# A change to a kernel

A Trainium2 kernel in Tile. Each change is traced through the code before it is run; then its result is given, and at the end why.

## The inputs

From the reference program:

~~~python
D_MODEL = 1024
BATCH = 1
SEQ = 512
DEPTH = 2
CHUNK = 64
Q_BLOCK = 128
D_MIX = D_MODEL
SSD_WIDTH = D_MIX // 2
SSD_HEAD_DIM = 64
SSD_HEADS = SSD_WIDTH // SSD_HEAD_DIM
SSD_GROUPS = 2
SSD_HPG = SSD_HEADS // SSD_GROUPS
SSD_STATE = 128
SSD_CONV = 4
SSD_CONV_DIM = SSD_WIDTH + 2 * SSD_GROUPS * SSD_STATE
SSD_IN = SSD_WIDTH + SSD_CONV_DIM + SSD_HEADS
FOX_WIDTH = D_MIX // 4
FOX_HEAD_DIM = 64
FOX_HEADS = FOX_WIDTH // FOX_HEAD_DIM
FOX_IN = 3 * FOX_WIDTH + FOX_HEADS
SCONV_WIDTH = D_MIX - SSD_WIDTH - FOX_WIDTH
SCONV_K = 3
SCONV_IN = 3 * SCONV_WIDTH
D_IN_PROJ = SSD_IN + FOX_IN + SCONV_IN
D_FF = 2816
ALPHA = (2 * DEPTH) ** 0.25
BETA = (8 * DEPTH) ** -0.25
LN_EPS = 1e-5
RMS_EPS = 1e-5
N_SUB = 3
kernel_name = "hybrid_ssd_fox_shortconv_macaron_deepnorm_adaln"
_first_inputs = setup_inputs
_narrow_inputs = setup_inputs
~~~

The reference program's inputs, by name, type and shape:

~~~text
x: float32 [1, 512, 1024]
c: float32 [1, 1024]
ln_in_g: float32 [1024]
ln_in_b: float32 [1024]
ada_w: float32 [2, 1024, 9216]
ada_b: float32 [2, 9216]
ffn1_w_in: float32 [2, 1024, 5632]
ffn1_w_out: float32 [2, 2816, 1024]
mix_w_in: float32 [2, 1024, 3084]
mix_w_out: float32 [2, 1024, 1024]
ssd_conv_w: float32 [2, 4, 1024]
ssd_conv_b: float32 [2, 1024]
ssd_dt_bias: float32 [2, 8]
ssd_a_log: float32 [2, 8]
ssd_d: float32 [2, 8]
ssd_norm_g: float32 [2, 512]
fox_f_bias: float32 [2, 4]
sconv_w: float32 [2, 3, 256]
ffn2_w_in: float32 [2, 1024, 5632]
ffn2_w_out: float32 [2, 2816, 1024]
ln_g: float32 [2, 3, 1024]
ln_b: float32 [2, 3, 1024]
~~~

## The kernel

This version passes the check below. Parts that the changes do not touch are left out, as marked.

~~~python
from contextlib import ExitStack
import concourse.bass as bass
import concourse.tile as tile
from concourse import mybir
from concourse._compat import with_exitstack
from concourse.masks import make_identity
F32 = mybir.dt.float32
F32R = mybir.dt.float32r
BF16 = mybir.dt.bfloat16
AF = mybir.ActivationFunctionType
ALU = mybir.AluOpType
AX = mybir.AxisListType
P = 128
D = 1024
T = 512
NT = T // P
KD = D // P
DFF = 2816
NPAIR = DFF // 256
DEPTH = 2
ALPHA = (2 * DEPTH) ** 0.25
LN_EPS = 1e-5
RMS_EPS = 1e-5
NEG = -1.0e30
NLONG = 15
NTMP = 9
NW = 5
NRAW = 9
GROUPS = (range(0, 3), range(3, 6), range(6, 8), range(8, NPAIR))
POS = 1
BPOS = 2
TICK = object()
CR = (1.0, 0.7)
C_Z, C_XS, C_B, C_C, C_DT = 0, 512, 1024, 1280, 1536
C_Q, C_K, C_V, C_F = 1544, 1800, 2056, 2312
C_SB, C_SC, C_SX = 2316, 2572, 2828
class InOrder:
    def __init__(self, tc, eng):
        self.tc, self.eng, self.prev, self.on = tc, eng, None, False
    def __getattr__(self, name):
        f = getattr(self.eng, name)
        def call(*a, **k):
            ins = f(*a, **k)
            if self.on:
                if self.prev is not None:
                    issue_after(self.tc, ins, self.prev)
                self.prev = ins
            return ins
        return call
def issue_after(tc, ins, prev):
    tc.add_manual_dep(ins.ins, prev.ins.name,
                      mybir.DependencyInfo(mybir.DependencyClass.NoSync, mybir.DependencyReason.DATA),
                      reason="issue order")
@with_exitstack
def trunk(ctx, tc, x, c, ln_in_g, ln_in_b, ada_w, ada_b, ffn1_w_in, ffn1_w_out,
          mix_w_in, mix_w_out, ssd_conv_w, ssd_conv_b, ssd_dt_bias, ssd_a_log,
          ssd_d, ssd_norm_g, fox_f_bias, sconv_w, ffn2_w_in, ffn2_w_out,
          ln_g, ln_b, out):
    nc = tc.nc
    pool, sp = nc.gpsimd, nc.sync
    pe, dve, act = (InOrder(tc, e) for e in (nc.tensor, nc.vector, nc.scalar))
    const = ctx.enter_context(tc.tile_pool(name="const", bufs=1))
    rawp = ctx.enter_context(tc.tile_pool(name="rawp", bufs=NRAW))
    sump = ctx.enter_context(tc.tile_pool(name="sump", bufs=6))
    whp = ctx.enter_context(tc.tile_pool(name="whp", bufs=NW))
    wlp = ctx.enter_context(tc.tile_pool(name="wlp", bufs=NW))
    lp = ctx.enter_context(tc.tile_pool(name="lp", bufs=NLONG))
    tp = ctx.enter_context(tc.tile_pool(name="tp", bufs=NTMP))
    hp = ctx.enter_context(tc.tile_pool(name="hp", bufs=1))
    sm = ctx.enter_context(tc.tile_pool(name="sm", bufs=3))
    psa = ctx.enter_context(tc.tile_pool(name="psa", bufs=8, space=bass.MemoryType.PSUM))
    def pa(shape, name):
        return psa.tile(shape, F32, tag="a", name=name)
    pb = pa
    def big(shape, dt, name):
        return sump.tile(shape, dt, tag="b", name=name)
    def raw4(shape, name, dt=F32):
        return rawp.tile(shape, dt, tag="q", name=name)
    def slot(shape, dt, name):
        return lp.tile(shape, dt, tag="s", name=name)
    def tmp(shape, name, dt=F32):
        return tp.tile(shape, dt, tag="t", name=name)
    def mm3(ps, lh, ll, rh, rl, first, last):
        pe.matmul(ps, ll, rh, start=first, stop=False)
        pe.matmul(ps, lh, rl, start=False, stop=False)
        mm_last[0] = pe.matmul(ps, lh, rh, start=False, stop=last)
    mm_last = [None]
    def after(ins, prev):
        if prev is not None:
            issue_after(tc, ins, prev)
    ident = const.tile([P, P], F32, name="ident")
    make_identity(nc, ident)
    ones = const.tile([P, P], F32, name="ones")
    pool.memset(ones, 1.0)
    mhalf = const.tile([P, 2], F32, name="mhalf")
    pool.memset(mhalf, -0.5)
    cT = const.tile([P, KD], F32, name="cT")
    xt = [const.tile([P, D], F32, name=f"x{t}") for t in range(NT)]
    def load_x(t):
        sp.dma_start(xt[t], x[0, t * P:(t + 1) * P, :])
    R_CW, R_CB, R_SW, R_NG, NROW = 72, 104, 112, 118, 122
    vT = [const.tile([P, NROW], F32, name=f"vT{l}") for l in range(DEPTH)]
    lnT = const.tile([P, 96], F32, name="lnT")
    firstT = const.tile([P, 32], F32, name="firstT")
    def rows_v(l):
        rows = slot([NROW, P], F32, f"rows{l}")
        act.dma_start(rows[0:72, :], ada_b[l].rearrange("(r p) -> r p", p=P))
        act.dma_start(rows[R_CW:R_CB, :], ssd_conv_w[l].rearrange("k (c p) -> (k c) p", p=P))
        act.dma_start(rows[R_CB:R_SW, :], ssd_conv_b[l].rearrange("(c p) -> c p", p=P))
        act.dma_start(rows[R_SW:R_NG, :], sconv_w[l].rearrange("k (c p) -> (k c) p", p=P))
        act.dma_start(rows[R_NG:NROW, :], ssd_norm_g[l].rearrange("(c p) -> c p", p=P))
        return rows
    def rows_ln():
        rows = slot([96, P], F32, "rowsl")
        act.dma_start(rows[0:48, :], ln_g.rearrange("l j (r p) -> (l j r) p", p=P))
        act.dma_start(rows[48:96, :], ln_b.rearrange("l j (r p) -> (l j r) p", p=P))
        return rows
    def rows_first():
        rows = slot([32, P], F32, "rowsf")
        sp.dma_start(rows[0:16, :], ada_b[0, 0:2 * D].rearrange("(r p) -> r p", p=P))
        sp.dma_start(rows[16:24, :], ln_in_g.rearrange("(r p) -> r p", p=P))
        sp.dma_start(rows[24:32, :], ln_in_b.rearrange("(r p) -> r p", p=P))
        return rows
    def columns(dst, rows):
        n = rows.shape[0]
        ps = pb([P, n], f"pv_{dst.tensor.name}")
        pe.transpose(ps, rows, ident[0:n, 0:n])
        dve.tensor_copy(dst, ps)
    identb = const.tile([P, P], BF16, name="identb")
    onesr = const.tile([P, P], F32R, name="onesr")
    upper = const.tile([P, P], F32, name="upper")
    slowr = const.tile([P, P], F32R, name="slowr")
    slow = const.tile([P, P], F32, name="slow")
    qb = const.tile([P, 2, 2, P], F32R, name="qb")
    negmb = const.tile([P, P], BF16, name="negmb")
    sgn12 = const.tile([P, 12], F32, name="sgn12")
    def masks():
        dve.tensor_copy(identb, ident)
        dve.tensor_copy(onesr, ones)
        pool.affine_select(upper, ones, pattern=[[1, P]], compare_op=ALU.is_ge, fill=0.0,
                           base=0, channel_multiplier=-1)
        pool.affine_select(slow, ones, pattern=[[-1, P]], compare_op=ALU.is_gt, fill=0.0,
                           base=0, channel_multiplier=1)
        dve.tensor_copy(slowr, slow)
        negm = tmp([P, P], "negm")
        pool.memset(negm, 0.0)
        for p in range(2):
            dve.tensor_copy(qb[:, :, p, :], negm[:, 0:2].unsqueeze(2).to_broadcast([P, 2, P]))
            for o in (64 - 64 * p, 96 - 64 * p):
                e = ident[o:o + 4, o:o + 4].rearrange("a (j p) -> a j p", p=2)[:, :, p]
                dve.tensor_copy(qb[o:o + 4, :, p, :], e.unsqueeze(2).to_broadcast([4, 2, P]))
        pool.affine_select(negm, negm, pattern=[[-1, P]], compare_op=ALU.is_ge, fill=NEG,
                           base=0, channel_multiplier=1)
        dve.tensor_copy(negmb, negm)
        pool.memset(sgn12[:, 0:4], -1.0)
        pool.memset(sgn12[:, 4:12], 1.0)
    bias12, na12, dbc = [], [], []
    def small_loads(l):
        b = const.tile([P, 12], F32, name=f"bias12{l}")
        sp.dma_start(b[:, 0:4], fox_f_bias[l].partition_broadcast(P))
        sp.dma_start(b[:, 4:12], ssd_dt_bias[l].partition_broadcast(P))
        bias12.append(b)
        na = const.tile([P, 12], F32, name=f"na12{l}")
        sp.dma_start(na[:, 4:12], ssd_a_log[l].partition_broadcast(P))
        pool.memset(na[:, 0:4], -1.0)
        na12.append(na)
        d = const.tile([P, 8], F32, name=f"dbc{l}")
        sp.dma_start(d, ssd_d[l].partition_broadcast(P))
        dbc.append(d)
    def neg_a():
        for na in na12:
            e = act.activation(na[:, 4:12], na[:, 4:12], AF.Exp)
            after(e, act_last[0])
            act_last[0] = e
            dve.tensor_scalar(na[:, 4:12], na[:, 4:12], -1.0, None, op0=ALU.mult)
    gates = {}
    aff = {}
    modA = [None] * 7
    modB = [None] * 7
    ln_done = [None]
    def ada_acc(l, col):
        w = ada_w[l].rearrange("(p k) f -> p k f", k=KD)
        acc = None
        for k in range(KD):
            raw = raw4([P, D], f"ra{l}_{col}_{k}")
            sp.dma_start(raw, w[:, k, col:col + D])
            act.activation(raw, raw, AF.Copy, scale=cT[:, k:k + 1])
            if k == 0:
                acc = raw
            else:
                pool.dma_start(acc, raw, accum_op=ALU.add)
            yield acc
        yield TICK
        yield acc
    def acc_split(acc):
        parts = []
        los = raw4([P, 2, 512], "gl", F32R)
        for h in range(2):
            hi, lo = tmp([P, 512], "gh", F32R), los[:, h]
            a = acc[:, h * 512:(h + 1) * 512]
            act.activation(hi, a, AF.Copy)
            dve.tensor_tensor(lo, a, hi.bitcast(F32), ALU.subtract)
            parts.append((hi, lo))
        return parts
    def acc_sum(ps, hi, lo):
        pe.matmul(ps, onesr, hi, start=True, stop=False)
        pe.matmul(ps, onesr, lo, start=False, stop=True)
    def new_mod(s):
        modA[s] = const.tile([P, KD], F32, name=f"modA{s}")
        modB[s] = const.tile([P, KD], F32, name=f"modB{s}")
    def mod_finish(s, a, b, psc, pss):
        l, j = divmod(s, 3)
        if s == 0:
            shift, scale, g, be = (firstT[:, r + a:r + b] for r in (0, 8, 16, 24))
        else:
            r = j * 24
            shift, scale = vT[l][:, r + a:r + b], vT[l][:, r + 8 + a:r + 8 + b]
            r = 8 * (s - 1)
            g, be = lnT[:, r + a:r + b], lnT[:, 48 + r + a:48 + r + b]
        sc, sh = modA[s][:, a:b], modB[s][:, a:b]
        mt = sm.tile([P, KD], F32, tag="mtmp", name="mtmp", bufs=2)[:, a:b]
        dve.scalar_tensor_tensor(sc, psc, 1.0, scale, op0=ALU.add, op1=ALU.add)
        dve.tensor_tensor(sh, pss, shift, ALU.add)
        dve.tensor_tensor(mt, sc, be, ALU.mult)
        dve.tensor_tensor(sh, sh, mt, ALU.add)
        dve.tensor_tensor(sc, sc, g, ALU.mult)
    def ada_ss(s):
        l, j = divmod(s, 3)
        new_mod(s)
        pres = []
        for which in (1, 0):
            acc = None
            for a in ada_acc(l, (j * 3 + which) * D):
                acc = acc if a is TICK else a
                yield a
            sums = sm.tile([P, KD], F32, tag=f"sums{which}", name=f"sums{which}", bufs=1)
            parts = acc_split(acc)
            yield TICK
            for h in range(2):
                ps = pb([P, 4, P], f"pm{s}_{which}_{h}")
                acc_sum(ps, *parts[h])
                dg = tmp([P, 4, P], "dg")
                dve.tensor_tensor(dg, ps, ident[:, None, :].to_broadcast([P, 4, P]), ALU.mult)
                dve.tensor_reduce(sums[:, h * 4:h * 4 + 4], dg, axis=AX.X, op=ALU.add)
            pres.append(sums)
        mod_finish(s, 0, KD, *pres)
    FIRST = ((0, 4), (4, 3), (7, 1))
    def ada_first(part, which):
        w = ada_w[0].rearrange("(p k) f -> p k f", k=KD)
        kk, nk = FIRST[part]
        n, nb = nk * P, ((2, 2), (1, 2), (8, 8))[part][which]
        c0 = which * D + kk * P
        raws = []
        for k in range(0, KD, nb):
            if part == 1 and which == 0:
                raw = slot([P, nb, n], F32, f"rf{part}_{which}_{k}")
            elif part > 0:
                raw = big([P, nb, n], F32, f"rf{part}_{which}_{k}")
            else:
                raw = (wlp, whp)[which].tile([P, nb, n], F32, tag=("wl", "wh")[which], name=f"rf{part}_{which}_{k}")
            sp.dma_start(raw, w[:, k:k + nb, c0:c0 + n])
            raws += [raw[:, i, :] for i in range(nb)]
        return raws
    def sum_first(part, raws):
        n = FIRST[part][1] * P
        acc = [None, None]
        for which in (1, 0):
            r = raws[(1 - which) * KD:(2 - which) * KD]
            a = acc[which] = tmp([P, n], f"af{part}_{which}")
            for k in range(KD):
                if k == 0:
                    dve.tensor_scalar(a, r[0], cT[:, 0:1], None, op0=ALU.mult)
                else:
                    dve.scalar_tensor_tensor(a, r[k], cT[:, k:k + 1], a, op0=ALU.mult, op1=ALU.add)
                yield acc
    def mod_first(part, acc):
        kk, nk = FIRST[part]
        ps = pb([P, 2, nk], f"pmf{part}")
        for which in (1, 0):
            for j in range(nk):
                pe.matmul(ps[:, which, j:j + 1], acc[which][:, j * P:(j + 1) * P], ones[:, 0:1],
                          start=True, stop=True)
        return lambda: mod_finish(0, kk, kk + nk, ps[:, 1], ps[:, 0])
    def ada_gate(s):
        l, j = divmod(s, 3)
        col = (j * 3 + 2) * D
        gate = [slot([P, 512], F32, f"gate{s}_{h}") for h in range(2)]
        for h in range(2):
            sp.dma_start(gate[h], ada_b[l, col + h * 512:col + h * 512 + 512].partition_broadcast(P))
        acc = None
        for a in ada_acc(l, col):
            acc = acc if a is TICK else a
            yield a
        parts = acc_split(acc)
        yield TICK
        for h in range(2):
            ps = pb([P, 512], f"pg{s}_{h}")
            acc_sum(ps, *parts[h])
            dve.tensor_tensor(gate[h], ps, gate[h], ALU.add)
        gates[s] = gate
    def ln_vectors(s):
        g, b = (ln_in_g, ln_in_b) if s == 0 else (ln_g[(s - 1) // 3, (s - 1) % 3], ln_b[(s - 1) // 3, (s - 1) % 3])
        for n, v in (("g", g), ("b", b)):
            for h in range(2):
                a = slot([P, 512], F32, f"ln{n}{s}_{h}")
                act.dma_start(a, v[h * 512:(h + 1) * 512].partition_broadcast(P))
                aff[s, n, h] = a
    pending = []
    credit = [0.0, 0.0]
    urgent = [False]
    def begin(*gens):
        pending.extend(gens)
        credit[0] = 0.0
        urgent[0] = True
        credit[1] = len(pending) and CR[0] if len(gens) > 2 else CR[1]
    def tick():
        credit[0] += 1.0 if urgent[0] else credit[1]
        while pending and credit[0] >= 1:
            try:
                if next(pending[0]) is TICK:
                    break
                credit[0] -= 1
            except StopIteration:
                pending.pop(0)
                urgent[0] = False
    def drain():
        while pending:
            try:
                next(pending[0])
            except StopIteration:
                pending.pop(0)
    def load(w, c0, r0, k, n, name):
        v = raw4([P, 1024], "r" + name)[:, :k * n].rearrange("p (k f) -> p k f", f=n)
        sp.dma_start(v, rows_of(w, c0, r0, k, n))
        return v
    def rows_of(w, c0, r0, k, n):
        return w[r0:r0 + k * P, c0:c0 + n].rearrange("(k p) f -> p k f", p=P)
    last = [None]
    def split(v, name, prev=None):
        a, b = v.shape[1], v.shape[2]
        wh = whp.tile([P, 1024], F32R, tag="wh", name="h" + name)[:, :a * b].rearrange("p (a b) -> p a b", b=b)
        wl = wlp.tile([P, 1024], F32R, tag="wl", name="l" + name)[:, :a * b].rearrange("p (a b) -> p a b", b=b)
        after(act.activation(wh, v, AF.Copy), last[0])
        after(dve.tensor_tensor(wl, v, wh.bitcast(F32), ALU.subtract), prev)
        return wh, wl
    def cols_unit(w, c0, name, prev=None):
        return [split(load(w, c0, h * 512, 4, 256, f"{name}_{h}"), f"{name}_{h}", prev) for h in range(2)]
    def rows_unit(w, r0, c0, nk, name, prev=None):
        return [split(load(w, c0, r0 + j * 256, 2, 512, f"{name}_{j}"), f"{name}_{j}", prev) for j in range(nk // 2)]
    hT = [None, None]
    def new_hT(s):
        hT[0] = hp.tile([P, KD, T], F32R, tag="hh", name=f"hh{s}")
        hT[1] = hp.tile([P, KD, T], F32R, tag="hl", name=f"hl{s}")
    def ln_stat(t, h, st, piece=None):
        n = 2 * 512 // st.shape[1]
        for i in range(h * 512 // n, (h + 1) * 512 // n):
            if piece is None or i % 2 == piece:
                dve.bn_stats(st[:, i, :], xt[t][:, i * n:(i + 1) * n])
    def new_st(t, n=2):
        return sm.tile([P, n, 6], F32, tag=f"st{t}", name=f"st{t}", bufs=1)
    def ln_mr(st):
        mv = sm.tile([P, 2], F32, tag="mv", name="mv")
        dve.bn_aggr(mv, st)
        ve = sm.tile([P, 1], F32, tag="ve", name="ve")
        dve.tensor_scalar(ve, mv[:, 1:2], LN_EPS, None, op0=ALU.add)
        rs = sm.tile([P, 1], F32, tag="rs", name="rs")
        pool.tensor_tensor(rs, ve, mhalf[:, 0:1], ALU.pow)
        return mv[:, 0:1], rs
    def finish(t, st):
        mu, rs = ln_mr(st)
        prev = None
        for h in range(2):
            hs = slice(h * 512, (h + 1) * 512)
            xh = xt[t][:, hs]
            after(dve.scalar_tensor_tensor(xh, xh, mu, aff[6, "g", h], op0=ALU.subtract, op1=ALU.mult), prev)
            prev = dve.scalar_tensor_tensor(xh, xh, rs, aff[6, "b", h], op0=ALU.mult, op1=ALU.add)
            sp.dma_start(out[0, t * P:(t + 1) * P, hs], xh)
    def ln_norm(t, st):
        mu, rs = ln_mr(st)
        dve.tensor_scalar(xt[t], xt[t], mu, rs, op0=ALU.subtract, op1=ALU.mult)
    last_tile = [None]
    hf32 = [None] * NT
    def modulate(s, t, prev=None):
        ts = slice(t * P, (t + 1) * P)
        if s % 3 != 1:
# ... lines 386 to 401 left out
    def transpose_first(kk):
        ps = pb([P, T], f"ptr0_{kk}")
        for t in range(NT):
            pe.transpose(ps[:, t * P:(t + 1) * P], xt[t][:, kk * P:(kk + 1) * P], ident)
        return ps
    def modulate_first(kk, ps):
        if kk % 2 == 0:
            hf32[kk // 2] = raw4([P, 2, T], f"hf0_{kk}")
        hf = hf32[kk // 2][:, kk % 2, :]
        act.activation(hf, ps, AF.Identity, scale=modA[0][:, kk:kk + 1], bias=modB[0][:, kk:kk + 1])
        act_last[0] = act.activation(hT[0][:, kk, :], hf, AF.Copy)
        yield
        ln_done[0] = dve.tensor_tensor(hT[1][:, kk, :], hf, hT[0][:, kk, :].bitcast(F32), ALU.subtract)
    H2 = T // 2
    def input_sums(s):
        lo4, hi4 = slice(0, 4), slice(4, 8)
        left, right = slice(0, H2), slice(H2, T)
        ops = {"11": (hT[0][:, lo4, left], hT[1][:, lo4, left]),
               "21": (hT[0][:, hi4, left], hT[1][:, hi4, left]),
               "22": (hT[0][:, hi4, right], hT[1][:, hi4, right]),
               "t4": (hT[0][:, lo4, right], hT[1][:, lo4, right])}
        for n in ("t3", "t1", "t2"):
            ops[n] = tuple(big([P, 4, H2], F32R, f"{n}{p}{s}") for p in "hl")
        def block(i, j, a):
            if s == 0:
                return hf32[2 * i + a][:, :, j * H2:(j + 1) * H2]
            return hf32[2 * j + a][:, 4 * i:4 * i + 4, :]
        def piece(v, a):
            return v[:, 2 * a:2 * a + 2, :] if s == 0 else v[:, :, a * P:(a + 1) * P]
        shape = [P, 2, H2] if s == 0 else [P, 4, P]
        made = {}
        for n in ("t3", "t1", "t2", "t4"):
            for a in range(2):
                f = made[n, a] = tmp(shape, f"f{n}{s}_{a}")
                if n == "t3":
                    dve.tensor_tensor(f, block(1, 1, a), block(0, 1, a), ALU.subtract)
                elif n == "t1":
                    dve.tensor_tensor(f, block(0, 0, a), block(0, 1, a), ALU.subtract)
                else:
                    of, b = (("t1", block(1, 1, a)), ("t2", block(1, 0, a)))[n == "t4"]
                    dve.scalar_tensor_tensor(f, made[of, a], -1.0, b, op0=ALU.mult, op1=ALU.subtract)
                hi, lo = (piece(v, a) for v in ops[n])
                act.activation(hi, f, AF.Copy)
                dve.tensor_tensor(lo, f, hi.bitcast(F32), ALU.subtract)
        return ops
    act_last = [None]
    st0 = [new_st(t) for t in range(NT)]
    def ln_in(t):
        ln_stat(t, 0, st0[t])
        yield
        ln_stat(t, 1, st0[t])
        mu, rs = ln_mr(st0[t])
        yield
        nb = sm.tile([P, 1], F32, tag="nb", name="nb")
        dve.scalar_tensor_tensor(nb, mu, -1.0, rs, op0=ALU.mult, op1=ALU.mult)
        act.activation(xt[t], xt[t], AF.Identity, scale=rs, bias=nb)
        yield
    def start():
# ... lines 460 to 470 left out
        def load_w(which):
            c0 = (0, DFF, 256)[which]
            return [load(ffn1_w_in[0], c0, h * 512, 4, 256, f"{names[which]}_{h}") for h in range(2 - which // 2)]
# ... lines 474 to 479 left out
        sums = [sum_first(part, r) for part, r in enumerate(raws)]
        acc = [None] * len(FIRST)
        def go(part, n):
            for _ in range(n):
                acc[part] = next(sums[part])
        units, banks, trs = [[], [], []], [], {}
        def lo(which, h):
            units[which].append(split(v[which][h], f"{names[which]}_{h}"))
        def mod(kk, *between):
            m = modulate_first(kk, trs[kk])
            next(m)
            for f in between:
                f()
            for _ in m:
                pass
        def products(k, whiches=(0, 1)):
            for which in whiches:
                for j in range(2):
                    wh, wl = (w[:, k % 4, j * P:(j + 1) * P] for w in units[which][k // 4])
                    mm3(banks[which][j], wh, wl, hT[0][:, k, :], hT[1][:, k, :], k == 0, k == KD - 1)
        def transposes(*kks):
            for kk in kks:
                trs[kk] = transpose_first(kk)
        go(0, 16)
        fin = mod_first(0, acc[0])
        lns = [ln_in(t) for t in range(NT)]
        order = [(0, 2), (1, 1), (0, 1), (1, 1), (2, 1), (1, 1)]
        for t, n in order:
            for _ in range(n):
                next(lns[t])
        columns(firstT, rf)
        order = [(2, 1), (3, 1), (2, 1), (3, 1)]
        for t, n in order:
            for _ in range(n):
                next(lns[t])
        fin()
        next(lns[3])
        for which in range(2):
            banks.append([pa([P, T], f"pf0_0_{which}_{j}") for j in range(2)])
        transposes(0, 1, 2)
        go(1, 4)
# ... lines 521 to 539 left out
        go(1, 8)
        fin = mod_first(1, acc[1])
        products(3, (1,))
        go(2, 4)
# ... lines 544 to 551 left out
        go(2, 5)
        fin = mod_first(2, acc[2])
        fin()
        products(6)
# ... lines 556 to 558 left out
        for e in (pe, dve, act):
            e.on = False
        last[0] = act_last[0]
        return banks, (v[2][0], units[2][0])
    def x_affine(s):
        ln_vectors(s)
        for t in range(NT):
            for h in range(2):
                xh = xt[t][:, h * 512:(h + 1) * 512]
                dve.tensor_tensor(xh, xh, aff[s, "g", h], ALU.mult)
                dve.tensor_tensor(xh, xh, aff[s, "b", h], ALU.add)
            yield
    def fold(s, ps, t, h, first, half, a=0, b=512):
        hs = slice(h * 512 + a, h * 512 + b)
        gy = tmp([P, 512], "gy")[:, a:b]
        ps, gate = ps[:, a:b], gates[s][h][:, a:b]
        if half:
            dve.scalar_tensor_tensor(gy, ps, -0.5, gate, op0=ALU.mult, op1=ALU.mult)
        else:
            dve.tensor_tensor(gy, ps, gate, ALU.mult)
        if first:
            dve.scalar_tensor_tensor(xt[t][:, hs], xt[t][:, hs], ALPHA, gy,
                                     op0=ALU.mult, op1=ALU.add)
        else:
            dve.tensor_tensor(xt[t][:, hs], xt[t][:, hs], gy, ALU.add)
    def by_token(ah, al):
        return lambda t: (ah[:, t * P:(t + 1) * P], al[:, t * P:(t + 1) * P])
    def ffn(s, w_in, w_out):
        affine = x_affine(s)
        ops = {}
        def whole(jp):
            if s > 0:
                units, banks = [], []
                for which in range(2):
                    units.append(cols_unit(w_in, which * DFF + jp * 256, f"i{s}_{jp}_{which}"))
                    banks.append([pa([P, T], f"pf{s}_{jp}_{which}_{j}") for j in range(2)])
                    tick()
                order = [(a, a + H2, j, which) for a in (0, H2) for which in range(2) for j in range(2)]
                for i, (a, b, j, which) in enumerate(order):
                    for k in range(KD):
                        wh, wl = (w[:, k % 4, j * P:(j + 1) * P] for w in units[which][k // 4])
                        mm3(banks[which][j][:, a:b], wh, wl, hT[0][:, k, a:b], hT[1][:, k, a:b], k == 0, k == KD - 1)
                    if i == POS:
                        last_tile[0](mm_last[0])
            else:
                banks = first_banks
            out = []
            for j in range(2):
                sg = tmp([P, T], "sg")
                act.activation(sg, banks[0][j], AF.Silu)
                dve.scalar_tensor_tensor(sg, sg, -1.0, banks[1][j], op0=ALU.mult, op1=ALU.mult)
                ah = slot([P, T], F32R, f"ah{s}_{jp}_{j}")
                al = slot([P, T], F32R, f"al{s}_{jp}_{j}")
                act_last[0] = act.activation(ah, sg, AF.Copy)
                dve.tensor_tensor(al, sg, ah.bitcast(F32), ALU.subtract)
                out.append(by_token(ah, al))
            return out
        def seven(jp):
            c0, name = jp * 256, f"i{s}_{jp}"
            early = (s, jp) == (0, 1)
            a11 = next_unit[0] if early else load(w_in, c0, 0, 4, 256, name + "a")
            a12 = load(w_in, c0, 512, 4, 256, name + "b")
            s3 = load(w_in, DFF + c0, 0, 4, 256, name + "c")
            pool.dma_start(s3, rows_of(w_in, c0, 0, 4, 256), accum_op=ALU.add)
            s1 = load(w_in, DFF + c0, 0, 4, 256, name + "d")
            pool.dma_start(s1, rows_of(w_in, DFF + c0, 512, 4, 256), accum_op=ALU.add)
            a22 = load(w_in, DFF + c0, 512, 4, 256, name + "e")
            def product(ps, w, n, first):
                wh, wl = w
                rh, rl = ops[n]
                for j in range(2):
                    js = slice(j * P, (j + 1) * P)
                    for k in range(4):
                        i = (j, k)
                        for x, y, st in ((wl, rh, first and i == (0, 0)), (wh, rl, False)):
                            pe.matmul(ps[:, j, :], x[:, k, js], y[:, k, :], start=st, stop=False,
                                      skip_group_check=True)
                        pe.matmul(ps[:, j, :], wh[:, k, js], rh[:, k, :], start=False, stop=i == (1, 3),
                                  skip_group_check=True)
            px, py, pw = (pa([P, 2, H2], f"p{n}{s}_{jp}") for n in "xyw")
            halves = [None, None]
            def store(th, f):
                ah = slot([P, 2, H2], F32R, f"ah{s}_{jp}_{th}")
                al = slot([P, 2, H2], F32R, f"al{s}_{jp}_{th}")
                act.activation(ah, f, AF.Copy)
                dve.tensor_tensor(al, f, ah.bitcast(F32), ALU.subtract)
                halves[th] = ah, al
            product(px, next_unit[1] if early else split(a11, name + "a"), "11", True)
            u1 = tmp([P, 2, H2], "u1")
            act.activation(u1, px, AF.Copy)
            yield
            product(py, split(a12, name + "b"), "21", True)
            dve.tensor_tensor(u1, u1, py, ALU.add)
            act.activation(u1, u1, AF.Silu)
            yield
            product(pw, split(s3, name + "c"), "t3", True)
            yield
            s2 = raw4([P, 4, 256], "s" + name)
            dve.tensor_tensor(s2, s1, a11, ALU.add)
            product(px, split(s2, name + "f"), "t2", False)
            u2 = tmp([P, 2, H2], "u2")
            act.activation(u2, px, AF.Copy)
            yield
            product(px, split(s1, name + "d"), "t1", False)
            u4 = tmp([P, 2, H2], "u4")
            act.activation(u4, px, AF.Copy)
            dve.tensor_tensor(u4, u4, pw, ALU.add)
            yield
            dve.tensor_tensor(s2, s2, a12, ALU.add)
            product(px, split(s2, name + "g"), "22", False)
            sg = tmp([P, 2, H2], "sg")
            act.activation(sg, px, AF.Silu)
            dve.tensor_tensor(u4, u4, sg, ALU.mult)
            store(1, u4)
            yield
            product(pw, split(a22, name + "e"), "t4", False)
            dve.tensor_tensor(u2, u2, pw, ALU.add)
            dve.tensor_tensor(u2, u2, u1, ALU.mult)
            store(0, u2)
            for j in range(2):
                acts.append(lambda t, j=j: tuple(v[:, j, (t % 2) * P:(t % 2 + 1) * P] for v in halves[t // 2]))
            yield
        for gi, grp in enumerate(GROUPS):
            acts = []
            prev = None
            for jp in grp:
                if jp == 0:
                    acts += whole(jp)
                    ops.update(input_sums(s))
                    if s == 0:
                        masks()
                        rows = [(vT[0], rows_v(0)), (vT[1], rows_v(1)), (lnT, rows_ln())]
                        small_loads(0)
                        small_loads(1)
                    continue
                cur = seven(jp)
                for g in (cur, prev, cur, prev, cur, prev, cur) if prev else (cur,) * 4:
                    next(g)
                    tick()
                if gi == 0:
                    next(affine)
                    next(affine)
                if s == 0 and jp == 3:
                    for r in rows:
                        columns(*r)
                    neg_a()
                prev = cur
            for _ in range(3):
                next(prev)
            last = grp is GROUPS[-1]
            if last and s == 5:
                ln_vectors(6)
            out_proj(s, w_out, grp[0] * 256, acts, True, gi == 0, last, 2)
    def out_proj(s, w_out, r0, acts, half, first, last, head):
        n = len(acts)
        end = (s, NT - 1) if s == 5 and last else None
        st = [new_st(t, 4 if end == (s, t) else 2) for t in range(NT)] if last else None
        if last and s < 5:
            new_hT(s + 1)
        ws, banks = [[], []], [None, None]
        def weights(h, a):
            for wh, wl in rows_unit(w_out, r0 + a * P, h * 512, 2, f"o{s}_{r0}_{h}_{a}"):
                ws[h] += [(wh[:, k, :], wl[:, k, :]) for k in range(2)]
            if a % 4 == 0:
                tick()
        def go(h, ks, ps, t, a=0, b=512):
            for k in ks:
                mm3(ps[:, a:b], *acts[k](t), *(w[:, a:b] for w in ws[h][k]), k == 0, k == n - 1)
        def bank(h, t):
            return pa([P, 512], f"po{s}_{r0}_{h}_{t}")
        if not last:
            for h in range(2):
                for a in range(0, n, 2):
# ... lines 732 to 750 left out
        for t in range(NT):
            for h in range(head == n, 2):
                if h == 1 and end == (s, t):
                    for piece in range(2):
                        a, b = piece * 256, piece * 256 + 256
                        ps = pa([P, 512], f"po{s}_last{piece}")
                        go(h, range(n), ps, t, a, b)
                        fold(s, ps, t, h, first, half, a, b)
                        ln_stat(t, h, st[t], piece)
                    continue
                ps = bank(1, t) if h == 1 else banks[0][t]
                go(h, range(head * (h == 0), n), ps, t)
                fold(s, ps, t, h, first, half)
# ... lines 764 to 772 left out
        if s < 5:
            last_tile[0] = lambda prev: modulate(s + 1, NT - 1, prev=prev)
    def mixer(s, l):
        w_in, w_out = mix_w_in[l], mix_w_out[l]
        def feat(c0, name, epi, halves=False, between=None):
            us = cols_unit(w_in, c0, name)
            banks = [pa([P, T], f"pj{name}_{j}") for j in range(2)]
            for (a, b) in (((0, 256), (256, 512)) if halves else ((0, 512),)):
                for j in range(2):
                    for k in range(KD):
                        wh, wl = (w[:, k % 4, j * P:(j + 1) * P] for w in us[k // 4])
                        mm3(banks[j][:, a:b], wh, wl, hT[0][:, k, a:b], hT[1][:, k, a:b], k == 0, k == KD - 1)
                    if between is not None and (a > 0) * 2 + j == BPOS:
                        between(mm_last[0])
            for j in range(2):
                epi(j, banks[j])
        v_l = vT[l]
        def conv_silu(ci, dst):
            pair = big([P, 2, T], F32, f"cv{s}_{ci}")
            def epi(j, ps):
                cc = ci + j
                w = lambda k: v_l[:, R_CW + k * 8 + cc:R_CW + k * 8 + cc + 1]
                acc = pair[:, j, :]
                act.activation(acc, ps, AF.Identity, scale=w(3), bias=v_l[:, R_CB + cc:R_CB + cc + 1])
                for sh in (1, 2, 3):
                    dve.scalar_tensor_tensor(acc[:, sh:], ps[:, :T - sh], w(3 - sh), acc[:, sh:],
                                             op0=ALU.mult, op1=ALU.add)
                silus.append(act.activation(acc, acc, AF.Silu))
                after(silus[-1], exp_done)
                dst[cc] = acc
            return epi
        xbc = {}
        silus = []
        v0 = sm.tile([P, NT, 12], F32, tag="v0", name="v0", bufs=1)
        us = []
        VU = ((0, 3), (3, 3), (6, 2))
        for u, (k0, nk) in enumerate(VU):
            v = raw4([P, 1024], f"rm{s}v{u}")[:, :nk * 268].rearrange("p (k f) -> p k f", f=268)
            rs = slice(k0 * P, (k0 + nk) * P)
# ... lines 812 to 828 left out
        def s48(name):
            return sm.tile([P, NT, 12], F32, tag=name, name=name, bufs=1)
        def b48(v):
            return v[:, None, :].to_broadcast([P, NT, 12])
# ... lines 833 to 835 left out
        act.activation(ee, av, AF.Exp, scale=-1.0)
# ... lines 837 to 846 left out
        a12 = s48("a12")
# ... lines 848 to 852 left out
        def decays(prev):
# ... lines 854 to 859 left out
            edec = sm.tile([P, 3, NT, 8], F32, tag="edec", name="edec", bufs=1)
# ... lines 861 to 879 left out
        affine = x_affine(s)
# ... lines 881 to 982 left out
        def ssd_out(i):
            y = xd[i].rearrange("p h d -> p (h d)")
            dve.tensor_tensor(y, y, zs[i], ALU.mult)
            ss = sm.tile([P, 2], F32, tag="ss", name="ss")
# ... lines 987 to 991 left out
            rs = sm.tile([P, 2], F32, tag="rs2", name="rs2")
# ... lines 993 to 1010 left out
        def q_epi(j, ps):
            for u in range(2):
                act.activation(qT[u][:, j, :], ps[:, u * 256:(u + 1) * 256], AF.Copy, scale=0.125)
        def k_epi(j, ps):
            for p in range(2):
                h = 2 * j + p
                mine, other = slice(64 * p, 64 * p + 64), slice(64 - 64 * p, 128 - 64 * p)
                kab = raw4([P, 2, T], f"kab{s}_{h}", F32R)
                a = kA[h] = kab[:, 0, :]
                b = kB[h] = kab[:, 1, :]
                act.activation(a[mine], ps[mine], AF.Copy)
                act.activation(a[other], ps[mine], AF.Copy)
                act.activation(b[other], ncf[other].bitcast(F32), AF.Copy)
                dve.tensor_tensor(b[mine], ps[mine], a[mine].bitcast(F32), ALU.subtract)
        fT = []
        def attn(i):
            n = (i + 1) * P
            pso = pb([P, 2, P], f"pfo{s}_{i}")
            probs = [None] * 4
            qa = tmp([P, 2, 2, P], f"qa{s}_{i}", F32R)
            q = qT[i // 2][:, :, (i % 2) * P:(i % 2 + 1) * P]
            for p in range(2):
                mine, other = slice(64 * p, 64 * p + 64), slice(64 - 64 * p, 128 - 64 * p)
                act.activation(qa[mine, :, p, :], q[mine], AF.Copy)
                act.activation(qb[mine, :, p, :], q[mine], AF.Copy)
                dve.tensor_tensor(qa[other, :, p, :], q[mine], qa[mine, :, p, :].bitcast(F32), ALU.subtract)
            def scores(h):
                m = max(n, 256)
                ps = pb([P, T], f"pS{s}_{i}_{h}")
                pe.matmul(ps[:, :m], qa[:, h // 2, h % 2, :], kA[h][:, :m], start=True, stop=False)
                pe.matmul(ps[:, :m], qb[:, h // 2, h % 2, :], kB[h][:, :m], start=False, stop=False)
                pe.matmul(ps[:, i * P:n], identb, negmb, start=False, stop=True)
                mx = sm.tile([P, 1], F32, tag="mx", name="mx")
                dve.reduce_max(mx, ps[:, :n], axis=AX.X)
                dve.tensor_scalar(mx, mx, -1.0, None, op0=ALU.mult)
                prob = tmp([P, T], "prob")
                sum_ = sm.tile([P, 1], F32, tag="sme", name="sme")
# ... lines 1048 to 1051 left out
            def values(h):
                pr, o = h // 2, (h % 2) * 64
                ps = pb([P, NT, P], f"pPT{s}_{i}_{h}")
                for j in range(i + 1):
                    pe.transpose(ps[:, j, :], probs[h][:, j * P:(j + 1) * P], ident)
                ptt = tmp([P, NT, P], "ptt")
                act.activation(ptt[:, :i + 1, :], ps[:, :i + 1, :], AF.Copy)
                for j in range(i + 1):
                    pe.matmul(pso[o:o + 64, pr, :], vv[j // 2][:, j % 2, h * 64:(h + 1) * 64],
                              ptt[:, j, :], start=j == 0, stop=j == i)
# ... lines 1062 to 1067 left out
            fh, fl = fhl[:, 0], fhl[:, 1]
            act.activation(fh, pso, AF.Copy)
            dve.tensor_tensor(fl, pso, fh.bitcast(F32), ALU.subtract)
            fT.append((fh, fl))
        cS, uS, gT = [], [], []
        def c_epi(j, ps):
            t_ = slot([P, T], F32, f"sc{s}_{j}")
            act.activation(t_, ps, AF.Copy)
            cS.append(t_)
        def x_epi(j, ps):
            u = cS[j]
            dve.tensor_tensor(u, ps, u, ALU.mult)
            w = lambda k: v_l[:, R_SW + 2 * k + j:R_SW + 2 * k + j + 1]
            a = slot([P, T], F32, f"su{s}_{j}")
            dve.tensor_scalar(a, u, w(2), None, op0=ALU.mult)
            for sh in (1, 2):
                dve.scalar_tensor_tensor(a[:, sh:], u[:, :T - sh], w(2 - sh), a[:, sh:],
                                         op0=ALU.mult, op1=ALU.add)
            uS.append(a)
        def b_epi(j, ps):
            a = uS[j]
            dve.tensor_tensor(a, ps, a, ALU.mult)
            gh = slot([P, T], F32R, f"gh{s}_{j}")
            gl = slot([P, T], F32R, f"gl{s}_{j}")
            act.activation(gh, a, AF.Copy)
            dve.tensor_tensor(gl, a, gh.bitcast(F32), ALU.subtract)
            gT.append((gh, gl))
# ... lines 1095 to 1108 left out
        attn(0)
        ssd_out(0)
        feat(C_SC, f"m{s}sc", c_epi)
        attn(1)
        ssd_out(1)
        feat(C_SX, f"m{s}sx", x_epi)
        attn(2)
        ssd_out(2)
        feat(C_SB, f"m{s}sb", b_epi)
        attn(3)
        ssd_out(3)
        acts = [(lambda t, k=k: (yT[t][0][:, k, :], yT[t][1][:, k, :])) for k in range(4)]
        acts += [(lambda t, k=k: (fT[t][0][:, k, :], fT[t][1][:, k, :])) for k in range(2)]
        acts += [by_token(*g) for g in gT]
        out_proj(s, w_out, 0, acts, False, True, True, len(acts))
    first_banks, next_unit = start()
    for s in range(6):
        l, j = divmod(s, 3)
        if j == 0:
            begin(ada_gate(s), ada_ss(s + 1), ada_gate(s + 1), ada_ss(s + 2))
            ffn(s, ffn1_w_in[l], ffn1_w_out[l])
        elif j == 1:
            mixer(s, l)
        else:
            begin(ada_gate(s), *([ada_ss(s + 1)] if s < 5 else []))
            ffn(s, ffn2_w_in[l], ffn2_w_out[l])
_INS = ['x', 'c', 'ln_in_g', 'ln_in_b', 'ada_w', 'ada_b', 'ffn1_w_in', 'ffn1_w_out',
        'mix_w_in', 'mix_w_out', 'ssd_conv_w', 'ssd_conv_b', 'ssd_dt_bias', 'ssd_a_log',
        'ssd_d', 'ssd_norm_g', 'fox_f_bias', 'sconv_w', 'ffn2_w_in', 'ffn2_w_out',
        'ln_g', 'ln_b']
_OUTS = [((1, 512, 1024), 'float32')]
def kernel(**inputs):
    import numpy as _np
    import concourse.bacc as _bacc
    import concourse.tile as _tile
    from concourse import mybir as _mybir
    from concourse.bass_utils import run_bass_kernel_spmd as _run
    nc = _bacc.Bacc("TRN2", target_bir_lowering=False, num_devices=1)
    arrays, args = {}, []
    for name in _INS:
        a = _np.ascontiguousarray(inputs[name])
        arrays[f"in_{name}_dram"] = a
        args.append(nc.dram_tensor(f"in_{name}_dram", a.shape, _mybir.dt.from_np(a.dtype), kind="ExternalInput").ap())
    for i, (shape, dtype) in enumerate(_OUTS):
        dt = _mybir.dt.from_np(_np.dtype(dtype))
        args.append(nc.dram_tensor(f"out_{i}_dram", shape, dt, kind="ExternalOutput").ap())
    with _tile.TileContext(nc) as tc:
        trunk(tc, *args)
    r = _run(nc, [arrays], core_ids=[0])
    got = tuple(r.results[0][f"out_{i}_dram"] for i in range(len(_OUTS)))
    return got[0]
~~~

## The check

Each version is built for the chip and then run in the instruction-level simulator with its race detector on. The run must end, and the outputs must be finite and agree with the reference within bounds. A version can fail by a data race, a semaphore race, a deadlock, NaN or inf, wrong values, a read of memory that it has not written, or a refusal by the build. The simulator fills memory that was never written with NaN and refuses most reads of bytes that still belong to an earlier tile. Tile gives a tile its slot at its first write; tiles of one tag take their slots in the order in which the code first writes them, while other ready work may be reordered; a deadlock over slots is found when the kernel is built.

## Change 1, to the kernel above

~~~diff
--- before.py
+++ after.py
@@ -68,10 +68,12 @@
     tp = ctx.enter_context(tc.tile_pool(name="tp", bufs=NTMP))
     hp = ctx.enter_context(tc.tile_pool(name="hp", bufs=1))
     sm = ctx.enter_context(tc.tile_pool(name="sm", bufs=3))
-    psa = ctx.enter_context(tc.tile_pool(name="psa", bufs=8, space=bass.MemoryType.PSUM))
+    psa = ctx.enter_context(tc.tile_pool(name="psa", bufs=4, space=bass.MemoryType.PSUM))
+    psb = ctx.enter_context(tc.tile_pool(name="psb", bufs=4, space=bass.MemoryType.PSUM))
     def pa(shape, name):
         return psa.tile(shape, F32, tag="a", name=name)
-    pb = pa
+    def pb(shape, name):
+        return psb.tile(shape, F32, tag="b", name=name)
     def big(shape, dt, name):
         return sump.tile(shape, dt, tag="b", name=name)
     def raw4(shape, name, dt=F32):
@@ -180,18 +182,23 @@
     ln_done = [None]
     def ada_acc(l, col):
         w = ada_w[l].rearrange("(p k) f -> p k f", k=KD)
-        acc = None
-        for k in range(KD):
-            raw = raw4([P, D], f"ra{l}_{col}_{k}")
-            sp.dma_start(raw, w[:, k, col:col + D])
-            act.activation(raw, raw, AF.Copy, scale=cT[:, k:k + 1])
-            if k == 0:
-                acc = raw
-            else:
-                pool.dma_start(acc, raw, accum_op=ALU.add)
-            yield acc
+        acc, raw = [None, None], None
+        for k in range(KD + 1):
+            prev = raw
+            if k < KD:
+                raw = raw4([P, D], f"ra{l}_{col}_{k}")
+                sp.dma_start(raw, w[:, k, col:col + D])
+                act.activation(raw, raw, AF.Copy, scale=cT[:, k:k + 1])
+            i = (k - 1) % 2
+            if k > 2:
+                pool.dma_start(acc[i], prev, accum_op=ALU.add)
+            elif k > 0:
+                acc[i] = prev
+            yield acc[0]
         yield TICK
-        yield acc
+        pool.dma_start(acc[0], acc[1], accum_op=ALU.add)
+        yield TICK
+        yield acc[0]
     def acc_split(acc):
         parts = []
         los = raw4([P, 2, 512], "gl", F32R)
@@ -635,7 +642,7 @@
                                       skip_group_check=True)
                         pe.matmul(ps[:, j, :], wh[:, k, js], rh[:, k, :], start=False, stop=i == (1, 3),
                                   skip_group_check=True)
-            px, py, pw = (pa([P, 2, H2], f"p{n}{s}_{jp}") for n in "xyw")
+            px, py, pw = (pp([P, 2, H2], f"p{n}{s}_{jp}") for n, pp in (("x", pa), ("y", pb), ("w", pb)))
             halves = [None, None]
             def store(th, f):
                 ah = slot([P, 2, H2], F32R, f"ah{s}_{jp}_{th}")
~~~

### Trace

1. The diff, hunk by hunk.
 - Pools: one PSUM pool of 8 (tag "a") becomes `psa` with 4 (tag "a") and `psb` with 4 (tag "b"). Every `pb` call moves to the second pool.
 - `ada_acc`: one running sum in `acc` becomes two, `acc[0]` and `acc[1]`. Each add is delayed by one trip, there is one merging DMA, and one more `TICK`. It touches rawp tag "q" (9 slots) and the pacing of `tick()`.
 - `seven`: px stays in `pa`; py and pw go to `pb`.

2. PSUM space. A `[P, T]` F32 tile is 512 x 4 = 2048 bytes, one bank; `[P, 4, P]`, `[P, 2, H2]` and `[P, NT, P]` are the same. 4 + 4 = 8 banks, which the Trainium skill's PSUM page gives as the whole memory. `psb` is a separate pool, so tag "b" does not collide with `sump`'s "b". Space closes.

3. Do four "a" banks suffice? `whole` holds 2 x 2 = 4. `feat` holds 2. The printed end of `out_proj` finishes `banks[0][t]`, folds it, then writes `bank(1, t)`: bank(1,0) needs only the fold of t=0, emitted before it. `seven` has px of cur and of prev, 2. In `start` the four `pf0_0` banks fill "a", and everything else printed there (`pv`, `pmf`, `ptr0`) is `pb`. The old pool also left four beside those once they were written. Printed users close; some lines of `start`, `out_proj` and the ssd functions are left out and are not guessed.

4. Do four "b" banks suffice in `seven`? The interleave is cur1, prev5, cur2, prev6, cur3, prev7, cur4. Prev's pw lives until prev7. Cur's py is written at cur2 and released by `dve.tensor_tensor(u1, u1, py, ALU.add)` in the same stage. Cur's pw is first written at cur3. Live at worst: prev pw, cur pw, one py not yet read, and a `pm`/`pg` bank from a tick. That is 4, and both py and the ada bank are released by work that needs no later "b" tile. In the printed part of `attn`, pso plus a scores bank plus a transpose bank makes 3. Closed on the printed lines.

5. Sum arithmetic in `ada_acc`, by hand.
 - k=0: `raw`=r0, prev=None, no add, yields `acc[0]`=None.
 - k=1: i=0, `acc[0]`=r0. k=2: i=1, `acc[1]`=r1.
 - k=3: i=0, `acc[0]`+=r2. k=4: `acc[1]`+=r3.
 - k=7: `acc[0]`+=r6. k=8: no load, i=1, `acc[1]`+=r7.
 - then `pool.dma_start(acc[0], acc[1], accum_op=ALU.add)`.
 All eight terms enter once. Does the None break a consumer? `acc = acc if a is TICK else a` stores None and later overwrites it; `tick` compares only with TICK. The final `yield acc[0]` sets the right tile before `acc_split`.

6. Is an accumulate racing another? The Trainium skill's DMA page warns that an accumulating DMA reads its destination and writes it later, so an overlapping write is lost. Adds to `acc[0]` share a tile, and so do those to `acc[1]`; the merge writes `acc[0]` and reads `acc[1]`. Tile records these write-after-write and read-after-write pairs and places a completion wait for each. The adds sit on the gpsimd queue, which that page requires for accumulate, and keep F32 on both sides. `act.activation(raw, ...)` precedes the add that reads it, through the same tracking. Closed.

7. Pacing: can `fold` look up `gates[s]` before it exists? `begin` sets credit 0 and urgent, so each tick adds 1. New gate: ticks 1 to 9 take k=0..8. Tick 10 has credit 1 and meets the first TICK. Tick 11 has credit 2, issues the merge and meets the second TICK. Tick 12 has credit 3, takes `acc[0]` (2 left), then `acc_split` and TICK. Tick 13 finishes and sets `gates[s]`. The old one finished at tick 11.

8. Ticks available for s=0, the tightest, since `whole` has none there: jp=1 gives 4, jp=2 gives 7, total 11. Group 0 then has n=6 acts. `weights(0, 0)` and `weights(0, 4)` each tick, making 13. A complete product for h=0 needs `ws[0][5]`, which comes from `weights(0, 4)`, so a fold must follow tick 13. The margin is zero but it holds. For s>0 `whole` adds 2, making 15.

9. The other deadlines. Each sum costs 10 credits (TICKs cost none and credit carries over). `begin` at j=0 queues gate, ss, gate, ss: six sums, about 60 credits at 1.0 per tick. Ticks in ffn(0): 11+4, 18+4, 11+2, 18, which is 68 before the last `out_proj`. `ada_ss(1)` needs only about half of this, so `modA[1]` exists in time. At j=2, gate and ss need about 30 credits: 13 ticks and then roughly 17/0.7 = 25 more, well below 68. Closed.

10. Slots of tag "q". An ada sum now holds acc0, acc1 and the newest raw across ticks: 3 instead of 1. When cur1 is emitted, prev still holds s1, a12, s2, a22. That is 7 of 9, and five loads follow: a11, a12, s3, s1, a22. Can they lock? a11 and a12 take the last two. The add of the pending raw needs no new slot and releases one for s3. The "wh" order is cur a, prev d, cur b, prev g. Prev d follows a11's split and releases prev s1 for cur s1. Cur b needs a12, loaded. Prev g needs prev a12 and s2, both resident, and releases both: one for a22, one for the next raw. Cur c needs s3, loaded.

11. Could a `gh` temporary, waiting for a late raw, block prev g? Tag "t" comes in code order, but prev g's split takes only "wh" and "wl"; its `sg` temporary comes after the product. So g's split releases its two raw slots before any wait on `gh`. At cur4 `s2` needs a slot: cur a11, a12, s1, a22 plus 3 ada make 7, so it fits.

12. Other holders of "q". In `input_sums` for s>0, the printed `block` uses four `hf32` tiles; with 3 ada tiles that is 7, and each load in `whole` is released by its split, leaving two moving slots. In `start`, 4 `hf0` and 5 loads make 9, but no ada work is pending until `begin`. `gl` appears as the sums die: at most 3 in total.

13. Weighing. No printed line gives an unordered access, an unwritten read or an illegal operand. The rounding changes only by the order of an fp32 sum. The riskiest new access is the lookup `gates[0]` in the first fold, closed by the tick in `weights(0, 4)`; next is the "q" count, closed by prev g's split. The left-out PSUM users of `pb` are the remaining uncertainty, and they would fail as a slot deadlock. The forecast is that the version passes.

Verdict before the run: it passes the check (chance of passing: 77 in 100).

### Result

The version deadlocked.

~~~text
DeadlockException: Deadlock detected!
Tile ah0_2_0_1135 (needed by I-1137, InstActivation from kernel.py::43) is waiting for a slot of tag 's' of pool 'lp' (bufs=15); all of that tag's slots are held by ah0_0_0_515, ah0_0_1_522, ah0_1_0_993, ah0_1_1_926, ah0_2_1_1101, al0_0_0_516, al0_0_1_523, al0_1_0_994, al0_1_1_927, al0_2_1_1102, gate0_0_653, gate0_1_654, rows0_583, rows1_589, rowsl_595.
Tile po0_0_1_0_1297 (needed by I-1301, InstMatmult from kernel.py::43) is waiting for a slot of tag 'a' of pool 'psa' (bufs=4); all of that tag's slots are held by po0_0_0_0_1183, po0_0_0_1_1184, po0_0_0_2_1185, po0_0_0_3_1186.
Tile hi0_3b_1434 (needed by I-1436, InstActivation from kernel.py::43) is waiting for a slot of tag 'wh' of pool 'whp' (bufs=5); all of that tag's slots are held by hi0_3a_1400, ho0_0_0_4_0_1160, ho0_0_1_0_0_1273, ho0_0_1_2_0_1283, ho0_0_1_4_0_1289.
Tile ri0_4d_1553 (needed by I-1554, InstDMACopy from kernel.py::341) is waiting for a slot of tag 'q' of pool 'rawp' (bufs=9); all of that tag's slots are held by ra0_4096_0_1174, ri0_3b_1387, ri0_3c_1389, ri0_3d_1392, ri0_3e_1395, ri0_4a_1546, ri0_4b_1548, ri0_4c_1550, si0_3_1500.
If the tiles on a line above must be live at the same time, raise bufs= for their tag or give some of them another tag.
  line 1162, in kernel: with _tile.TileContext(nc) as tc:
~~~

## Trying a fix

Line 1 of the message: `ah0_2_0` wants one of 15 "s" slots, held by ten halves of acts, two gates and three rows. Group 0 needs 12 + 2 + 3 = 17. `columns` frees the rows only at `jp == 3`. What can free slots sooner is `ah0_1_1`, `al0_1_1`, `ah0_2_1`, `al0_2_1`, once the products of tokens 2 and 3 are done for both h. No fold can help: the first `gy` in tag "t" is t=0's, which needs `ah0_2_0`. So by this route four banks per h must be open together, eight in all. Line 2 shows `po0_0_1_0` waiting behind four `po0_0_0_*`: `bufs=4` for tag "a" set this off, and step 3 missed it. The other lines likely follow. A repair must give h=1 four other banks; `bank`, likely called by the left-out loop too, does so from `psb`.

~~~diff
--- before.py
+++ after.py
@@ -733,5 +733,5 @@
                 mm3(ps[:, a:b], *acts[k](t), *(w[:, a:b] for w in ws[h][k]), k == 0, k == n - 1)
         def bank(h, t):
-            return pa([P, 512], f"po{s}_{r0}_{h}_{t}")
+            return (pa, pb)[h]([P, 512], f"po{s}_{r0}_{h}_{t}")
         if not last:
             for h in range(2):
~~~

Four h=0 banks in `psa` and four h=1 banks in `psb` make the eight again, so tokens 2 and 3 finish and release four "s" slots, two more than `ah0_2_0` and `al0_2_0` need. PSUM stays at 8 banks. The "wh" line already shows all three h=1 weights resident. The new risk is an ada or transpose bank ahead of h=1 in tag "b" that waits for a later temporary; the order of the left-out lines decides it, but passing is likelier. Chance of passing: 82 in 100.

The patched version passed the check.

The run confirms that h=1 banks from `psb` end the deadlock; it was not run on a chip. The patch cures the fault and gives up part of the split: h=1 banks share tag "b" with the ada banks. "What can free slots sooner" is too narrow: `ah0_0_*` and `al0_0_*` can as well, after k=0 and k=1 in all eight banks, and so can `ah0_1_0` and `al0_1_0`, after k=2 and k=3 of tokens 0 and 1 for both h. "A repair must give h=1 four other banks" is too strict: calling `columns` on the three rows before the `out_proj` of group 0 would leave 14 tiles for the 15 slots; that was not run. That the first `gy` is t=0's guesses at left-out lines.

## Why change 1 failed

The rule that decides the case is that a slot is held until its tile's last reader, which comes from the message and the stated Tile behaviour. Every group-0 activation tile has readers in h=0 and in h=1, so none can leave tag "s" while the h=1 products lack banks. Before the change `pb = pa` over 8 banks protected these lines: h=1 could open four banks while the four of h=0 were still held.

On a chip. The build stops while the instructions are being ordered, so no program exists and nothing reaches a chip.

The trace in hindsight. Step 3 went wrong. It closed bank demand with "bank(1,0) needs only the fold of t=0, emitted before it", taken from the closing t loop. Group 0 has last=False and enters `if not last:` with `for h in range(2):`, whose body is partly left out. Even so, "needs only the fold" was the alarm: that fold needs the last activation of jp 2, and nobody asked whether that tile could get its slot.

No step counted tag "s", though the printed code gives the count: four `slot` calls per jp, two in `ada_gate`, three rows. The four tiles of `ln_vectors(0)` are read by `x_affine` alone and are not among the holders in the message. With more tiles than `NLONG`, early h=1 products were essential.

Step 13's ranking was therefore wrong, and the uncertainty it kept open was over left-out users of `pb`, while the banks that ran out were drawn through `pa`. The patched version moves only the h=1 banks of `bank` to `pb` and passes, so four "b" banks carry them beside the ada sums. The full "wh" and "q" tags in the message follow from the same jam: the patch changes neither tag, and the build then ends.

To carry over. When a PSUM pool is split, count every other tag whose tiles cannot be freed before work that needs those banks. If that tag is oversubscribed, as 17 tiles for 15 slots here, the banks lost may be the ones that let its earlier tiles be consumed.
